# Rescheduling the early residual and gate work inside the expert loop: second token tile, pair fetches and final-gain load

A Trainium2 kernel in raw Bass, reviewed for correctness before it was run.

## The reference

~~~python
import math
import jax, jax.numpy as jnp
from jax import lax
import numpy as np
D_MODEL = 1024
BATCH = 1
SEQ = 512
DEPTH = 1
D_MIX = D_MODEL
D_POOL = D_MIX // 2
POOL_WINDOWS = (2, 4, 8, 16)
N_POOL_GROUPS = len(POOL_WINDOWS)
POOL_GROUP = D_POOL // N_POOL_GROUPS
D_SSM = D_MIX - D_POOL
SSM_GROUP = 16
N_SSM_GROUPS = D_SSM // SSM_GROUP
SSM_STATE = 64
N_DIR = 2
DT_MIN = 0.001
DT_MAX = 0.1
N_EXPERT_GROUPS = 4
EXPERTS_PER_GROUP = 8
TOP_K_IN_GROUP = 2
D_EXPERT = D_MODEL // 4
D_PLE = 256
RMS_EPS = 1e-6
kernel_name = 'hymba_pool_s5_hmoe_block'
F32 = jnp.float32
def rmsnorm(x, g):
    xf = x.astype(F32)
    y = xf * lax.rsqrt(jnp.mean(xf * xf, axis=-1, keepdims=True) + RMS_EPS)
    return (y * g.astype(F32)).astype(x.dtype)
def centred_window_mean(x, w):
    s = x.shape[1]
    xf = x.astype(F32)
    cs = jnp.concatenate([jnp.zeros_like(xf[:, :1]), jnp.cumsum(xf, axis=1)], axis=1)
    t = jnp.arange(s)
    lo = jnp.clip(t - w // 2, 0, s)
    hi = jnp.clip(t - w // 2 + w, 0, s)
    total = jnp.take(cs, hi, axis=1) - jnp.take(cs, lo, axis=1)
    return total / (hi - lo).astype(F32)[None, :, None]
def pool_mixer(u, pool_w, pool_scale):
    outs = []
    for gi, w in enumerate(POOL_WINDOWS):
        ug = u[..., gi * POOL_GROUP:(gi + 1) * POOL_GROUP]
        diff = (centred_window_mean(ug, w) - ug.astype(F32)).astype(u.dtype)
        outs.append(diff @ pool_w[gi])
    return jnp.concatenate(outs, axis=-1) * pool_scale
def ssm_scan_direction(u_c, lam_bar, b_bar, c):
    bu = jnp.einsum('bsgc,gnc->bsgn', u_c, b_bar)
    a = jnp.broadcast_to(lam_bar, bu.shape)
    def combine(left, right):
        a_l, b_l = left
        a_r, b_r = right
        return a_l * a_r, a_r * b_l + b_r
    _, states = lax.associative_scan(combine, (a, bu), axis=1)
    return jnp.einsum('bsgn,gcn->bsgc', states, c).real
def ssm_mixer(u, a_re, a_im, log_dt, b_re, b_im, c_re, c_im, d, glu_w, glu_b):
    bsz, s, _ = u.shape
    uf = u.astype(F32)
    u_c = uf.reshape(bsz, s, N_SSM_GROUPS, SSM_GROUP).astype(jnp.complex64)
    y = uf * d.astype(F32)
    for di in range(N_DIR):
        lam = lax.complex(a_re[di].astype(F32), a_im[di].astype(F32))
        dt = jnp.exp(log_dt[di].astype(F32))[:, None]
        lam_bar = jnp.exp(lam * dt)
        b_bar = ((lam_bar - 1.0) / lam)[..., None] * lax.complex(b_re[di].astype(F32), b_im[di].astype(F32))
        c = lax.complex(c_re[di].astype(F32), c_im[di].astype(F32))
        if di == 0:
            yd = ssm_scan_direction(u_c, lam_bar, b_bar, c)
        else:
            yd = jnp.flip(ssm_scan_direction(jnp.flip(u_c, axis=1), lam_bar, b_bar, c), axis=1)
        y = y + yd.reshape(bsz, s, D_SSM)
    z = jax.nn.gelu(y)
    gate = jax.nn.sigmoid(z @ glu_w.astype(F32) + glu_b.astype(F32))
    return (z * gate).astype(u.dtype)
def hierarchical_moe(v, grp_w, grp_b, exp_w, exp_b, w_gate, w_up, w_down):
    bsz, s, dm = v.shape
    t = v.reshape(-1, dm)
    tf = t.astype(F32)
    grp_prob = jax.nn.softmax(tf @ grp_w.astype(F32) + grp_b.astype(F32), axis=-1)
    grp_p, grp_idx = lax.top_k(grp_prob, 1)
    exp_logits = jnp.einsum('td,gde->tge', tf, exp_w.astype(F32)) + exp_b.astype(F32)
    sel_logits = jnp.take_along_axis(exp_logits, grp_idx[:, :, None], axis=1)[:, 0]
    exp_prob = jax.nn.softmax(sel_logits, axis=-1)
    top_w, top_idx = lax.top_k(exp_prob, TOP_K_IN_GROUP)
    top_w = top_w / jnp.sum(top_w, axis=-1, keepdims=True)
    exp_comb = jnp.sum(jax.nn.one_hot(top_idx, EXPERTS_PER_GROUP, dtype=F32) * top_w[..., None], axis=1)
    combine = jax.nn.one_hot(grp_idx[:, 0], N_EXPERT_GROUPS, dtype=F32)[:, :, None] * (grp_p * exp_comb)[:, None, :]
    out = jnp.zeros((t.shape[0], dm), F32)
    for g in range(N_EXPERT_GROUPS):
        hg = jax.nn.silu(jnp.einsum('td,edf->tef', t, w_gate[g])) * jnp.einsum('td,edf->tef', t, w_up[g])
        hg = hg * combine[:, g, :, None].astype(hg.dtype)
        out = out + jnp.einsum('tef,efd->td', hg, w_down[g]).astype(F32)
    return out.astype(v.dtype).reshape(bsz, s, dm)
def setup_inputs(seed: int = 0) -> dict:
    key = jax.random.key(seed)
    ks = jax.random.split(key, 32)
    L = DEPTH
    G, N, C = N_SSM_GROUPS, SSM_STATE, SSM_GROUP
    GE, E, F = N_EXPERT_GROUPS, EXPERTS_PER_GROUP, D_EXPERT
    nrm = lambda k, shape, scale: jax.random.normal(k, shape, F32) * scale
    a_im_base = jnp.pi * jnp.arange(N, dtype=F32)
    return {
        'x': jax.random.normal(ks[0], (BATCH, SEQ, D_MODEL), F32),
        'p': jax.random.normal(ks[1], (DEPTH, BATCH, SEQ, D_PLE), F32),
        'g_mix': 1.0 + nrm(ks[2], (L, D_MODEL), 0.05),
        'w_in': nrm(ks[3], (L, D_MODEL, D_MIX), D_MODEL ** -0.5),
        'pool_w': nrm(ks[4], (L, N_POOL_GROUPS, POOL_GROUP, POOL_GROUP), POOL_GROUP ** -0.5),
        'pool_scale': 1.0 + nrm(ks[5], (L, D_POOL), 0.05),
        'ssm_a_re': -0.5 + nrm(ks[6], (L, N_DIR, G, N), 0.01),
        'ssm_a_im': a_im_base + nrm(ks[7], (L, N_DIR, G, N), 0.01),
        'ssm_log_dt': jax.random.uniform(ks[8], (L, N_DIR, G), F32, math.log(DT_MIN), math.log(DT_MAX)),
        'ssm_b_re': nrm(ks[9], (L, N_DIR, G, N, C), (2 * C) ** -0.5),
        'ssm_b_im': nrm(ks[10], (L, N_DIR, G, N, C), (2 * C) ** -0.5),
        'ssm_c_re': nrm(ks[11], (L, N_DIR, G, C, N), 0.5),
        'ssm_c_im': nrm(ks[12], (L, N_DIR, G, C, N), 0.5),
        'ssm_d': nrm(ks[13], (L, D_SSM), 1.0),
        'glu_w': nrm(ks[14], (L, D_SSM, D_SSM), D_SSM ** -0.5),
        'glu_b': nrm(ks[15], (L, D_SSM), 0.02),
        'w_out': nrm(ks[16], (L, D_MIX, D_MODEL), D_MIX ** -0.5),
        'g_ffn': 1.0 + nrm(ks[17], (L, D_MODEL), 0.05),
        'router_grp_w': nrm(ks[18], (L, D_MODEL, GE), D_MODEL ** -0.5),
        'router_grp_b': nrm(ks[19], (L, GE), 0.01),
        'router_exp_w': nrm(ks[20], (L, GE, D_MODEL, E), D_MODEL ** -0.5),
        'router_exp_b': nrm(ks[21], (L, GE, E), 0.01),
        'exp_w_gate': nrm(ks[22], (L, GE, E, D_MODEL, F), D_MODEL ** -0.5),
        'exp_w_up': nrm(ks[23], (L, GE, E, D_MODEL, F), D_MODEL ** -0.5),
        'exp_w_down': nrm(ks[24], (L, GE, E, F, D_MODEL), F ** -0.5),
        'g_ple': 1.0 + nrm(ks[25], (L, D_MODEL), 0.05),
        'ple_gate_w': nrm(ks[26], (L, D_MODEL, D_MODEL), D_MODEL ** -0.5),
        'ple_gate_b': nrm(ks[27], (L, D_MODEL), 0.02),
        'ple_proj_w': nrm(ks[28], (L, D_PLE, D_MODEL), D_PLE ** -0.5),
        'g_final': 1.0 + nrm(ks[29], (D_MODEL,), 0.05),
    }
def reference(x, p, g_mix, w_in, pool_w, pool_scale, ssm_a_re, ssm_a_im, ssm_log_dt,
              ssm_b_re, ssm_b_im, ssm_c_re, ssm_c_im, ssm_d, glu_w, glu_b, w_out,
              g_ffn, router_grp_w, router_grp_b, router_exp_w, router_exp_b,
              exp_w_gate, exp_w_up, exp_w_down, g_ple, ple_gate_w, ple_gate_b,
              ple_proj_w, g_final):
    h = x
    for i in range(DEPTH):
        u = rmsnorm(h, g_mix[i])
        z = u @ w_in[i]
        a = pool_mixer(z[..., :D_POOL], pool_w[i], pool_scale[i])
        s = ssm_mixer(z[..., D_POOL:], ssm_a_re[i], ssm_a_im[i], ssm_log_dt[i],
                      ssm_b_re[i], ssm_b_im[i], ssm_c_re[i], ssm_c_im[i], ssm_d[i],
                      glu_w[i], glu_b[i])
        h = h + jnp.concatenate([a, s], axis=-1) @ w_out[i]
        h = h + hierarchical_moe(rmsnorm(h, g_ffn[i]), router_grp_w[i], router_grp_b[i],
                                 router_exp_w[i], router_exp_b[i], exp_w_gate[i],
                                 exp_w_up[i], exp_w_down[i])
        gate = jax.nn.sigmoid(rmsnorm(h, g_ple[i]) @ ple_gate_w[i] + ple_gate_b[i])
        h = h + gate * (p[i] @ ple_proj_w[i])
    return rmsnorm(h, g_final)
_drawn_inputs = setup_inputs
def setup_inputs(seed=0):
    import zlib
    import numpy as np
    out = dict(_drawn_inputs(seed))
    spreads = {}
    factors = {'ssm_a_re': 200.0,
     'glu_b': 17.111,
     'router_grp_b': 6.151,
     'router_exp_b': 5.533,
     'g_ple': 7.125,
     'ple_gate_b': 44.974,
     'ssm_a_im': 2.733,
     'ssm_b_re': 2.979,
     'ssm_b_im': 2.879,
     'ssm_c_im': 2.823}
    for name, (base, spread) in spreads.items():
        noise = np.random.default_rng([zlib.crc32(name.encode()), seed]).standard_normal(out[name].shape)
        drawn = base * np.exp(spread * noise) if base else spread * noise
        out[name] = __import__('jax').numpy.asarray(drawn.astype(out[name].dtype))
    for name, factor in factors.items():
        out[name] = (out[name] * factor).astype(out[name].dtype)
    return out
~~~

## The kernel before

This version passed the check below.

Parts that the change does not touch are left out, as marked.

~~~python
from contextlib import ExitStack
import concourse.bass as bass
import numpy as np
from concourse import mybir
ALU = mybir.AluOpType
ACT = mybir.ActivationFunctionType
AX = mybir.AxisListType
F32 = mybir.dt.float32
I32 = mybir.dt.int32
P = 128
T = 512
DM = 1024
NT = T // P
KC = DM // P
DP = 512
WINDOWS = (2, 4, 8, 16)
PAD = 8
PW_ = T + 2 * PAD
G = 32
CH = 16
NS = 64
L = 8
NCH = T // L
GB = 8
NB = G // GB
NG = 4
NEG = 8
NE = NG * NEG
DE = 256
DPLE = 256
EPS = 1e-6
CAP = 64
HALF = CAP // 2
FIRST, HIGH, LOW = 8, 16, 8
NU = FIRST + HIGH + LOW // 2
SORTED = HIGH + LOW
EARLY = 3
REDONE = 2
DOUBLE = (12, 16, 20, 24)
SINGLE = tuple(u for u in range(FIRST, NU) if u not in DOUBLE)
DONE = (12, 17, 23)
ROUNDS = T // CAP
PIECE = 2048
NPIECE = 22
LOADS = 8
YBUF = 3
XBUF = 2
TWO_PI = 6.283185307179586
PI_LO = 3.1415925
# ... lines 50 to 52 left out
ROUND = 12582912.0
EMPTY = 2 * T
def constants():
# ... lines 56 to 59 left out
    for i, w in enumerate(WINDOWS):
        for k in range(PAD):
            edge[i, 0, k] = w / (min(k - w // 2 + w, T) - max(k - w // 2, 0))
            t = T - PAD + k
            edge[i, 1, k] = w / (min(t - w // 2 + w, T) - max(t - w // 2, 0))
    edge = np.broadcast_to(edge.reshape(1, -1), (P, 64))
    count = np.broadcast_to(np.arange(P, dtype=np.float32), (P, P))
# ... lines 67 to 71 left out
    unit = [SINGLE[r] if r < HIGH else DOUBLE[(r - HIGH) // 2] for r in range(SORTED)]
    part = np.broadcast_to(np.array([sum(u > d for d in DONE) for u in unit], np.float32), (P, SORTED))
    return np.ascontiguousarray(np.concatenate([ident, tri, ones, edge, lower, pair, half, tie, count, part], 1),
                                np.float32)
C_ID, C_TRI, C_ONE, C_EDGE, C_LOW, C_PAIR, C_HALF, C_TIE, C_NUM, C_PART, C_END = (
# ... lines 77 to 96 left out
def build(nc, A, out):
    ctx = ExitStack()
    with ctx:
        def sb(name, width, dt=F32):
            return ctx.enter_context(nc.sbuf_tensor(name, [P, width], dt))
        def sem(name):
            return ctx.enter_context(nc.semaphore(name))
        def scratch(name, shape, dt=F32):
            return nc.dram_tensor(name, shape, dt, kind="Internal").ap()
        ALL = (0, P)
        FWD, BWD = (0, NS), (NS, P)
# ... lines 108 to 133 left out
        bank = [ctx.enter_context(nc.psum_tensor(f"bank{k}", [P, 512], F32)) for k in range(8)]
        V_MIX, V_FFN, V_PLE, V_POOL, V_D, V_GLU, V_FB = 0, 8, 36, 24, 28, 32, 44
# ... lines 136 to 140 left out
        M_PART, M_FOLD = 1536, 1536 + 3 * P
        R_CW, R_CWN = 0, 4608
        R_U = 9216
        R_BB, R_BBI = R_U + 2048, R_U + 2048 + 528
        R_CL = R_BB + 1056
        R_W = R_CL + 1024
        R_T = R_W + 2048
        R_X = R_T + 4096
        R_CRAW = R_CW
        R_K = R_W
        R_PW = R_T
        R_PC = R_PW + 18 * G
        R_CS, R_CD = R_PC + 27 * G, R_PC + 27 * G + 512
        R_TMP = R_CD + 512
        R_GLU = R_T
        R_Y = R_U
        R_YC = R_X
        R_ZG = R_X + 2048
        R_LAM = R_X
        R_BRAW = R_X + 2560
        assert R_TMP + 1152 <= R_X and R_X + 65 * 64 <= 12 * PIECE
        B_KB, KB = 0, 48
        M_WT, M_XO, M_XN = 0, 0, 0
        M_PT, M_PW = 4096, 4096 + 2 * PW_
        M_XT, M_SG, M_HT, M_Y, M_XG = 0, 2048, 2304, 2560, 4096
        Z_SSM, Z_POOL = 0, NB * T
        RW_TF, RW_KEY, RW_POS, RW_HOT, RW_NUM, RW_MOST, RW_AUX, RW_TOK = 0, 32, 56, 64, 96, 97, 112, 256
        RW_LOWS, RW_LOW, RW_E, RW_LAST, RW_X, RW_G, RW_N, RW_W, RW_P = 98, 128, 160, 176, 180, 200, 220, 224, 240
        RW_LACK, RW_FLAG, RW_SRC, RW_PA = 244, 247, 64, 264
        RW_AHEAD, RW_TOP, RW_RANK, RW_STEP = 99, 100, 108, 109
        PS_LOW, PS_POS = 256, 304
        Q = {"oh": M_XG, "X1": M_XT + DM}
# ... lines 173 to 196 left out
        FIN_IN = PPW_IN + 16
# ... lines 198 to 225 left out
        d4_done, ex_done, mask_done, rank_ps, place_done, tbl_ps, slot_done, tbl_filled, tbl_set, idx_done = (
            sem(n) for n in ("d4_done", "ex_done", "mask_done", "rank_ps", "place_done", "tbl_ps", "slot_done",
                             "tbl_filled", "tbl_set", "idx_done"))
        ppt_ps, ppt_sb, pp_ps, pp_done = sem("ppt_ps"), sem("ppt_sb"), sem("pp_ps"), sem("pp_done")
        xg_ready = [sem(f"xg_ready{k}") for k in range(XBUF)]
        ys_stored = [sem(f"ys_stored{k}") for k in range(YBUF)]
        xT_ps, xT_sb, gu_ps, sg_sb, hg_sb, hT_ps, hT_sb, dn_ps, dn_sb = (
            sem(n) for n in ("xT_ps", "xT_sb", "gu_ps", "sg_sb", "hg_sb", "hT_ps", "hT_sb", "dn_ps", "dn_sb"))
        sort_ps, sort_sb, aux_moved = sem("sort_ps"), sem("sort_sb"), sem("aux_moved")
        COUNTED, ORDERED, PERMUTED, PLACED = 1, 2, 3, 4
        HOT, LISTED, TURNED, CLASSED, AUX, INVERTED, SPREAD = 1, 2, 3, 6, 12, 13, 13 + 2 * (NT - EARLY)
        AUX_STORED, AUX_BACK, SLOTS_BACK = 16 * (1 + NT), 16 * (1 + NT + 1), 16 * (1 + NT + 3)
        o_w, o_tbl, o_idx, o_xg, o_st, o_turn = (sem("o_" + n) for n in ("w", "tbl", "idx", "xg", "st", "turn"))
        eps_set, p_in = sem("eps_set"), sem("p_in")
        ld_pairs = [sem(f"ld_pairs{t}") for t in range(NT)]
        comb, gate_ps, gate_in, gate_sb, gated, fin_done = (
            sem(n) for n in ("comb", "gate_ps", "gate_in", "gate_sb", "gated", "fin_done"))
        stored, half_root = sem("stored"), sem("half_root")
        again_dve, again_pe, again_act, again_in = scan_b, k_ps, zw_done, tbl_set
        AGAIN_DVE, AGAIN_PE, AGAIN_ACT, AGAIN_IN = NCH - 2, 6, 4, 16 * 2 * NT
        DVE_TILE, PE_TILE, ACT_TILE = 11, 4, 4
        ident = at(cst, ALL, C_ID, [[1, P]])
        ident32 = at(cst, (0, 32), C_ID, [[1, 32]])
        B_PIN, B_TMP, B_WT = 2, 3, 4
        E_BANK = (6, 6, 6, 4)
        PS_A2, PS_T1, PS_T2 = 0, 4 * G, 6 * G
        K_BANK = (2, 1, 6, 7, 4, 5)
        Y_BANK, A_BANK, P_BANK = (0, 1, 2, 4), (5, 6, 7), (2, 4, 2, 4)
        YT_BANK, G_BANK = (3, 0, 5, 1), (2, 4, 7, 6)
        XO_CUT = (0, 12, 24, 36, 48, 58, NCH)
        ZP_ORDER, M_ORDER = (3, 2, 1, 0), (0, 2, 1, 3)
        def y_split(b):
            return (at(ring, ALL, R_Y + b // 2 * 2 * T + b % 2 * 4 * CH, [[CH, 4], [P, L], [1, CH]]),
                    at(bank[Y_BANK[b]], ALL, 0, [[P, 4], [CH, L], [1, CH]]))
        def es_rows(b, half, col, n):
            if b < 3:
                return at(moe, ALL, M_PT + half * 512 + col, [[1, n]])
            return at(zbuf, ALL, Z_POOL + half * PW_ + PAD + col, [[1, n]])
        PP_BANK = (0, 6)
        P_ROWS, P_PROJ = 12, {13: (0, 1, 2), 15: (3, 4, 5), 17: (6, 7)}
        P_LAST = max(P_PROJ)
        T_BANK, GT_BANK = ((0, 6), (0, 6), (6, 7), (4, 5)), ((7, 0), (7, 0), (6, 7), (4, 5))
        EARLY_AT, FETCHED_AT, ROWS_AT = (19, 23, 27), (16, 19, 24), (14, 17, 22, 25)
        H_BANK, LOG_BANK = (0, 2, 4, 2), (1, 3, 5, 2)
        ROOT3, ROOT4 = (5, 6, 7, 10), (8, 9, 11, 12)
        def members(u):
            return 2 if u in DOUBLE else 1
        def early_pieces(u):
            return [(u, k, i) for k in (0, 1) for i in range(members(u))]
        def late_pieces(u):
            return [(u, 2, i) for i in range(members(u))]
        ORDER = early_pieces(0) + [x for u in range(NU - 1) for x in early_pieces(u + 1) + late_pieces(u)] + late_pieces(NU - 1)
        SPOT, AFTER = list(range(NPIECE)), [None] * NPIECE
        KEPT = {10: 5, 11: 5, 16: 12, 17: 12, 0: 13, 1: 13, 2: 13, 3: 13, 18: 14, 5: 16, 20: 18, 4: 24, 19: 22, 21: 26}
        for q in range(3 * NE):
            if len(SPOT) < 3 * NE and ORDER[len(SPOT)][0] <= KEPT.get(SPOT[q], NU):
                SPOT.append(SPOT[q])
                AFTER.append(q)
        def place(u, k):
            found = []
            for n in range(members(u)):
                i = SPOT[ORDER.index((u, k, n))]
                found.append((ring, i * PIECE) if i < 12 else (big, (i - 12) * PIECE) if i < 16 else
                             (zbuf, (i - 16) * PIECE) if i < 18 else (h, (i - 18) * PIECE) if i < 20 else (ut, (i - 20) * PIECE))
            return (found * 2)[:2]
        def landed(u, per):
            return 16 * per * sum(members(v) for v in range(u % LOADS, u + 1, LOADS))
        G_LOAD, PPW_LOAD = (64, 66), 34
        E_PPW, E_PIN, E_PPT = 10 * PIECE, 11 * PIECE, 11 * PIECE + NT * DPLE
        NA = NT - 1
        E_WPLE = (0, 2 * PIECE)
        O_SLOT, O_Y = 6 * PIECE, (NU - 3) % YBUF
        E_BP, E_GF = E_PIN, E_PIN + DM
        def pairs_at(t):
            return ((ring, 5 * PIECE), (ring, 10 * PIECE), (ring, 4 * PIECE), (ut, 0))[t]
        def out_at(t, col, width):
            return at(pairs_at(t)[0], ALL, pairs_at(t)[1] + col, [[1, width]])
# ... lines 303 to 313 left out
        def stores(e):
            return 16 * (e // YBUF)
        x_d = A["x"].rearrange("b s d -> (b s) d")
        wg_d = A["exp_w_gate"].rearrange("l g e d f -> (l g e) d f")
# ... lines 318 to 478 left out
        def _(act):
# ... lines 480 to 710 left out
            def y_out(e):
                act.wait_ge(dn_ps, e + 1)
                least(act, ys_stored[e % YBUF], stores(e))
                copy(at(moe, ALL, M_Y + e % YBUF * 512, [[1, 512]]), bank[4 + e % 2][:, :], dn_sb)
            def p_rows_out():
                act.wait_ge(ppt_ps, 1)
                for j in range(2):
                    copy(at(ring, ALL, E_PPT + j * T, [[1, T]]), bank[PP_BANK[j]][:, :], ppt_sb)
            def pp_out(n):
                act.wait_ge(pp_ps, n + 1)
                copy(at(zbuf, ALL, n * 512, [[1, 512]]), bank[PP_BANK[n % 2]][:, :], pp_done)
            def root(ss, rs, t, count):
                mean_root(at(h, ALL, t * DM, [[1, DM]]), sg_at(2 * t, DM), ss, t, ss_done)
                act.wait_ge(ss_done, NT + count)
                act.activation(at(small, ALL, rs + t, [[1, 1]]), at(small, ALL, ss + t, [[1, 1]]), ACT.Sqrt,
                               bias=at(small, ALL, S_EPS, [[1, 1]]), scale=1.0 / DM).then_inc(rms_root, 1)
            def sigmoid(n):
                act.wait_ge(gate_in, n + 1)
                act.activation(sg_at(n), sg_at(n), ACT.Sigmoid).then_inc(gate_sb, 1)
            def norm3(t):
                act.wait_ge(comb, combined_rows(t, 1))
                root(S_SS3, S_RS3, t, ROOT3[t])
            silu(0)
            for e in range(NU):
                for n in P_PROJ.get(e, ()):
                    pp_out(n)
                if e + 1 < NU:
                    silu(e + 1)
                if e == P_ROWS:
                    p_rows_out()
                    act.dma_start(at(ring, ALL, E_BP, [[1, DM]]), dr(A["ple_gate_b"], 0, [[0, P], [1, DM]])
                                  ).then_inc(ld_bias, 16)
                if e == 0:
                    act.wait_ge(slot_done, 1)
                y_out(e)
                if e == P_LAST:
                    act.wait_ge(pp_ps, 2 * NT)
                    act.dma_start(at(ring, ALL, E_GF, [[1, DM]]), dr(A["g_final"], 0, [[0, P], [1, DM]])
                                  ).then_inc(ld_fin, 16)
                if e == 18:
                    norm3(0)
                if e == 20:
                    sigmoid(0)
                    sigmoid(1)
                if e == 22:
                    norm3(1)
                if e == 24:
                    sigmoid(2)
                    sigmoid(3)
                if e == 26:
                    norm3(2)
            act.wait_ge(sort_sb, AUX)
            with act.If(most(act) > CAP):
                act.wait_ge(dn_sb, NU)
                with act.Fori(0, ROUNDS) as r:
                    with act.Fori(0, NE) as e:
                        turn = act.snap(r * NE + e + 1)
                        count = act.snap(turn + NU)
                        act.wait_ge(gu_ps, count)
                        act.activation(at(moe, (0, CAP), M_SG, [[1, DE]]), at(bank[1], (0, CAP), 0, [[1, DE]]),
                                       ACT.Silu).then_inc(sg_sb, 1)
                        act.wait_ge(dn_ps, count)
                        copy(at(moe, ALL, M_Y + O_Y * 512, [[1, 512]]), bank[4][:, :], dn_sb)
                for t in range(EARLY):
                    done = AGAIN_DVE + t * DVE_TILE
                    act.wait_ge(again_dve, done + 6)
                    mean_root(at(h, ALL, t * DM, [[1, DM]]), sg_at(2 * t, DM), S_SS3, t, again_act)
                    act.wait_ge(again_act, AGAIN_ACT + t * ACT_TILE + 1)
                    act.activation(at(small, ALL, S_RS3 + t, [[1, 1]]), at(small, ALL, S_SS3 + t, [[1, 1]]), ACT.Sqrt,
                                   bias=at(small, ALL, S_EPS, [[1, 1]]), scale=1.0 / DM).then_inc(again_act, 1)
                    for n in range(2 if t < REDONE else 0):
                        act.wait_ge(again_dve, done + 10 + n)
                        act.activation(sg_at(2 * t + n), sg_at(2 * t + n), ACT.Sigmoid).then_inc(again_act, 1)
            with act.Else():
                pass
            warm(1)
            def norm4(t):
                act.wait_ge(gated, 2 * (t + 1))
                root(S_SS4, S_RS4, t, ROOT4[t])
            def square_half(n, col):
                act.wait_ge(gated, n + 1)
# ... lines 792 to 794 left out
            norm4(1)
            norm3(NT - 1)
            sigmoid(4)
            sigmoid(5)
# ... lines 799 to 810 left out
        def _(dve):
# ... lines 812 to 845 left out
            seq(dve.scalar_tensor_tensor(lam(5), lam(6), -TP3, lam(5), ALU.mult, ALU.add))
            dve.tensor_scalar(lam(7), lam(5), PI_LO, -PI_LO, ALU.min, ALU.max).then_inc(lam_red, 1)
            seq(tt(lam(10), are, are, ALU.mult))
            seq(tt(lam(11), aim, aim, ALU.mult))
# ... lines 850 to 1008 left out
            def cv(off, dims):
                return at(cst, ALL, off, dims)
            def peak(o, i, op=ALU.max):
                seq(dve.tensor_reduce(o, i, AX.X, op))
            def pick(o, a, b, c, op0, op1):
# ... lines 1014 to 1135 left out
            peak(qv("r1", [[1, 2 * NT]]), qv("pa", [[NE, 2 * NT], [1, NE]]), ALU.add)
            own.do(dve.tensor_reduce(at(rw, ALL, RW_MOST, [[1, 1]]), at(bank[5], ALL, NT * NE, [[1, NE]]), AX.X, ALU.max))
            def x_out(k, signal, rows=0, gain=V_FFN):
                for n in range(2):
# ... lines 1140 to 1156 left out
            own.settle()
            seq(dve.max(by_expert(RW_TOP, LOW), key))
            own.do(pick(key, key, by_expert(RW_TOP + LOW - 1, 1), ahead, ALU.is_lt, ALU.mult))
            own.do(dve.tensor_scalar(by_expert(RW_RANK, 1), by_expert(RW_TOP + LOW - 1, 1), by_expert(RW_POS, 1), 0.0, ALU.add,
# ... lines 1161 to 1183 left out
            def order():
# ... lines 1185 to 1188 left out
                own.do(pick(at(rw, (0, 1), RW_FLAG, [[1, 1]]), at(rw, (0, 1), RW_FLAG, [[1, 1]]), CAP / HALF,
                            at(rw, (0, 1), RW_MOST, [[1, 1]]), ALU.mult, ALU.max))
                dve.tensor_copy(at(logit, (0, NE), 0, [[1, P]]), at(bank[7], (0, NE), P, [[1, P]])).then_inc(sort_sb, 1)
            def permuted():
                dve.wait_ge(sort_ps, PERMUTED)
                seq(dve.tensor_scalar(at(tblw, ALL, FIRST, [[1, NU - FIRST]]), bank[7][:, 0:NU - FIRST], float(EMPTY), 0.0,
                                      ALU.add, ALU.max))
                indices(FIRST, NU - FIRST)
            def classes():
# ... lines 1198 to 1202 left out
            def positions():
# ... lines 1204 to 1227 left out
                own.do(tt(at(rw, (0, 1), RW_LACK, [[1, 2]]), at(rw, (0, 1), RW_LACK, [[1, 2]]),
                          at(rw, (0, 1), RW_LACK + 2, [[1, 2]]), ALU.max))
                seq(tt(col(RW_W, NT + rows), col(RW_W, NT + rows), col(RW_X, NT + rows), ALU.mult))
                own.do(tt(at(flag, (0, 1), 0, [[1, 1]]), at(rw, (0, 1), RW_LACK, [[1, 1]]),
                          at(rw, (0, 1), RW_LACK + 1, [[1, 1]]), ALU.max))
                peak(col(RW_P), at(rw, ALL, RW_W, [[1, NT], [NT, EARLY + 1]]), ALU.add)
                dve.tensor_copy(pos_i[:, :], col(RW_P)).then_inc(sort_sb, 1)
# ... lines 1235 to 1259 left out
            def step_hidden(e):
                dve.wait_ge(sg_sb, e + 1)
                least(dve, hT_ps, e)
                hidden(bank[1 + e % 2], hg_sb)
            def step(e, between=None):
                if e != 1:
                    step_hidden(e)
# ... lines 1267 to 1314 left out
            def pairs_added(t):
                dve.wait_ge(ld_pairs[t], 32)
                for n in range(2):
                    pair_added(t, n, 0).then_inc(comb, 1)
# ... lines 1319 to 1329 left out
                    dve.wait_ge(comb, paired(t, n) + 2)
                    dve.scalar_tensor_tensor(hv, hv, scale_at(t, 0), bank[T_BANK[t][n]][:, :], ALU.mult, ALU.add
                                             ).then_inc(comb, 1)
            def gained(t, n):
                return tt(at(ut, ALL, t * DM + n * 512, [[P, 4], [1, P]]), at(bank[T_BANK[t][n]], ALL, 0, [[P, 4], [1, P]]),
                          at(vec, ALL, V_PLE + 4 * n, [[1, 4], [0, P]]), ALU.mult)
            def turned_g_ple(t):
                for n in range(2):
                    dve.wait_ge(turned_ps, KC + 1 + NT + 2 * t + n + 1)
                    gained(t, n).then_inc(ut_done, 1)
            def root3(t):
                inverse(S_RS3 + t, 1, NT + ROOT3[t])
            def gate_row(n):
                return dve.scalar_tensor_tensor(sg_at(n), bank[GT_BANK[n // 2][n % 2]][:, :], at(small, ALL, S_RS3 + n // 2, [[1, 1]]),
                                                at(ring, ALL, E_BP + n % 2 * 512, [[1, 512]]), ALU.mult, ALU.add)
            def gate(n):
                dve.wait_ge(gate_ps, n + 1)
                gate_row(n).then_inc(gate_in, 1)
            def gated_sum(n):
                sg, hv = sg_at(n), at(h, ALL, n * 512, [[1, 512]])
                dve.wait_ge(gate_sb, n + 1)
                seq(tt(sg, sg, at(zbuf, ALL, n * 512, [[1, 512]]), ALU.mult))
                tt(hv, hv, sg, ALU.add).then_inc(gated, 1)
            def scaled(t, col, width):
                return dve.scalar_tensor_tensor(out_at(t, col, width), at(h, ALL, t * DM + col, [[1, width]]),
                                                at(small, ALL, S_RS4 + t, [[1, 1]]), at(ring, ALL, E_GF + col, [[1, width]]),
                                                ALU.mult, ALU.mult)
            def root4(t):
                inverse(S_RS4 + t, 1, NT + ROOT4[t])
            def final(t):
                if t == 0:
                    dve.wait_ge(ld_fin, FIN_IN)
                scaled(t, 0, DM).then_inc(fin_done, 1)
            for e in range(NU):
                step(e, {20: 1, 24: 3}.get(e))
                if e == 2:
                    positions()
                if e == 9:
                    inverted()
                if e == 18:
                    early_sum(0)
                if e == 19:
                    turned_g_ple(0)
                    root3(0)
                    dve.wait_ge(ld_bias, BIAS_IN)
                    gate(0)
                if e == 22:
                    early_sum(1)
                if e == 23:
                    turned_g_ple(1)
                    root3(1)
                    gate(2)
                if e == 26:
                    early_sum(2)
            turned_g_ple(2)
            root3(2)
            with dve.If(most(dve) > CAP):
                with dve.Fori(0, ROUNDS) as r:
                    with dve.Fori(0, NE) as e:
                        turn = dve.snap(r * NE + e + 1)
                        twice = dve.snap(turn * 32)
                        count = dve.snap(turn + NU)
                        rows_count = dve.snap(turn * 2 + NU)
                        dve.wait_ge(o_tbl, twice)
                        tokens(at(gidx_o, ALL, 0, [[1, 1]]), at(tblw, ALL, e, [[1, 1]]), o_idx)
                        half_rows(at(sidx_o, ALL, 0, [[1, 1]]), at(tblw, ALL, e, [[1, 1]]), o_idx)
                        dve.wait_ge(xT_ps, rows_count)
                        x_out(0, xT_sb)
                        dve.wait_ge(sg_sb, count)
                        hidden(bank[1], hg_sb)
                        dve.wait_ge(hT_ps, count)
                        dve.tensor_copy(at(moe, ALL, M_HT, [[1, P]]), bank[3][:, 0:P]).then_inc(hT_sb, 1)
                dve.wait_ge(again_in, AGAIN_IN + 32 * EARLY)
                again = Chain(dve, again_dve)
                again.n = AGAIN_DVE
                for t in range(EARLY):
                    for n in range(2):
                        for k in range(2):
                            again.do(pair_added(t, n, k))
                            again.settle()
                    for n in range(2):
                        again.do(scaled_sum(t, n))
                    for n in range(2):
# ... lines 1413 to 1445 left out
        def _(pool):
# ... lines 1447 to 1473 left out
            for b in range(NB):
# ... lines 1475 to 1487 left out
                pool.wait_ge(cw_built, b + 1)
            for step, i in enumerate(ZP_ORDER):
                w = WINDOWS[i]
                pool.wait_ge(zw_done, step + 1)
                z = Z_POOL + i * PW_
                src, base, n, k = ring, R_BB + step % 2 * PW_, 1, 0
                own.settle()
                while n < w:
# ... lines 1496 to 1507 left out
                pool.tensor_tensor(zi, at(moe, ALL, mean, [[1, T]]), zi, ALU.subtract).then_inc(diff_done, 1)
                pool.wait_ge(diff_done, step + 1)
            for n in range(2 * NT):
                pool.wait_ge(wo0_sb, n + 1)
# ... lines 1512 to 1536 left out
            def gather(q):
                least(pool, xT_ps, 2 * (q - XBUF + 1))
                least(pool, xg_ready[q % XBUF], (q - 1) // XBUF * 16)
                rows_in(q % XBUF, gidx_all[:, q:q + 1], xg_ready[q % XBUF])
            def scatter(e):
                pool.wait_ge(dn_sb, e + 1)
                least(pool, ys_stored[e % YBUF], stores(e))
                rows_out(e % YBUF, sidx_all[:, e:e + 1], ys_stored[e % YBUF])
            def fetch(t, done):
                home, off = pairs_at(t)
                by_place(at(home, ALL, off, [[1, 2 * DM]]), pair_rows, t, done)
            def by_place(o, rows, t, done):
                pool.indirect_dma_start(o, None, rows, bass.IndirectOffsetOnAxis(ap=inv_i[:, t:t + 1], axis=0),
                                        bounds_check=T - 1, oob_is_err=False).then_inc(done, 16)
            def fetch_rows(t, done):
                by_place(at(h, ALL, t * DM, [[1, DM]]), v_d, t, done)
            def give(rows, index, last, t, col, width):
                pool.indirect_dma_start(rows, bass.IndirectOffsetOnAxis(ap=index, axis=0), out_at(t, col, width), None,
                                        bounds_check=last, oob_is_err=False).then_inc(stored, 16)
            def by_position(t):
                pool.indirect_dma_start(posaux_d, bass.IndirectOffsetOnAxis(ap=pos_i[:, t:t + 1], axis=0),
                                        at(rw, ALL, RW_SRC + 4 * t, [[1, 4]]), None,
                                        bounds_check=T - 1, oob_is_err=False).then_inc(aux_moved, 16)
            def slot_scale(i):
                pool.indirect_dma_start(at(wslot, ALL, 2 * i, [[1, 2]]), None, aux_d,
                                        bass.IndirectOffsetOnAxis(ap=tblw[:, NU - 2 + i:NU - 1 + i], axis=0),
                                        bounds_check=2 * T - 1, oob_is_err=False).then_inc(aux_moved, 16)
            gather(1)
            pool.wait_ge(tbl_ps, 1)
            seq(pool.memset(at(moe, ALL, M_XG, [[1, DM]]), 0.0))
            gather(2)
            pool.wait_ge(idx_done, 6)
            pool.wait_ge(slot_done, 1)
            for e in range(NU - 2):
                scatter(e)
                if e % 2 == 0 and e // 2 + XBUF + 1 < NU // 2:
                    gather(e // 2 + XBUF + 1)
                if e == 3:
                    pool.wait_ge(sort_sb, AUX)
                    pool.dma_start(dr(aux_d, 0, [[4, P], [4 * P, NT], [1, 4]]), at(rw, ALL, RW_AUX, [[4, NT], [1, 4]])
                                   ).then_inc(aux_moved, 16)
                    by_position(0)
                if e == 4:
                    by_position(1)
                    by_position(2)
                if e == 5:
                    by_position(3)
                if e == 6:
                    pool.wait_ge(aux_moved, AUX_STORED)
                    pool.dma_start(at(rw, ALL, RW_PA, [[4, NT], [1, 4]]), dr(posaux_d, 0, [[4, P], [4 * P, NT], [1, 4]])
                                   ).then_inc(aux_moved, 16)
                if e == 9:
                    pool.wait_ge(sort_sb, INVERTED)
                    pool.wait_ge(gu_ps, 5)
                    for t in range(NT):
                        pool.indirect_dma_start(at(ring, ALL, E_PIN + t * DPLE, [[1, DPLE]]), None, p_d,
                                                bass.IndirectOffsetOnAxis(ap=inv_i[:, t:t + 1], axis=0),
                                                bounds_check=T - 1, oob_is_err=False).then_inc(p_in, 16)
                if e == 11:
                    slot_scale(0)
                    slot_scale(1)
                for t in range(EARLY):
                    if e == FETCHED_AT[t]:
                        for k in range(YBUF):
                            pool.wait_ge(ys_stored[k], 16 * len(range(k, DONE[t] + 1, YBUF)))
                        if t == 1:
                            pool.wait_ge(pp_ps, 2 * NT)
                        fetch(t, ld_pairs[t])
                if e in ROWS_AT:
                    fetch_rows(ROWS_AT.index(e), ld_pairs[ROWS_AT.index(e)])
            for k in range(YBUF):
                pool.wait_ge(ys_stored[k], 16 * len(range(k, NU - 2, YBUF)))
            def note(k):
                return pool.tensor_tensor(at(fill, (0, 1), 4 + k, [[1, 1]]), at(fill, (0, 1), 0, [[1, 1]]),
                                          at(fill, (0, 1), 1, [[1, 1]]), ALU.add)
            with pool.If(most(pool) > CAP):
                pool.wait_ge(slot_done, 1)
                for c in range(2 * NT):
                    pool.indirect_dma_start(tbl_d, bass.IndirectOffsetOnAxis(ap=slot_i[:, c:c + 1], axis=0),
                                            pair_i[:, c:c + 1], None).then_inc(tbl_set, 16)
                pool.wait_ge(tbl_set, 16 * 2 * NT)
                note(3).then_inc(o_turn, 1)
                with pool.Fori(0, ROUNDS) as r:
                    with pool.Fori(0, NE) as e:
                        turn = pool.snap(r * NE + e + 1)
                        dma16 = pool.snap(turn * 16)
                        both = pool.snap(turn * 2)
                        count = pool.snap(turn + NU)
                        place = pool.snap(r * (CAP * NE))
                        pool.wait_ge(o_turn, turn)
                        for k in range(2):
                            pool.dma_start(at(tblw, (k * CAP, (k + 1) * CAP), 0, [[1, NE]]),
                                           dr(tbl_d, place, [[NE, CAP], [1, NE]])).then_inc(o_tbl, 16)
                        pool.wait_ge(o_idx, both)
                        note(0)
                        rows_in(0, gidx_o[:, 0:1], o_xg)
                        pool.wait_ge(dn_sb, count)
                        note(1)
                        rows_out(O_Y, sidx_o[:, 0:1], o_st)
                        pool.wait_ge(o_st, dma16)
                        note(2).then_inc(o_turn, 1)
                for x in (NU - 2, NU - 1):
                    pool.memset(at(moe, ALL, M_Y + x % YBUF * 512, [[1, 512]]), 0.0).then_inc(o_turn, 1)
                pool.wait_ge(gate_sb, 2 * REDONE)
                pool.wait_ge(gate_ps, 2 * EARLY)
                pool.wait_ge(rms_root, NT + ROOT3[REDONE])
                for t in range(EARLY):
                    fetch(t, again_in)
                    fetch_rows(t, again_in)
                pool.wait_ge(again_act, AGAIN_ACT + REDONE * ACT_TILE + 2)
            with pool.Else():
                pass
            pool.wait_ge(gate_ps, 2 * REDONE)
            fetch(3, ld_pairs[3])
            def gated_sum(n):
                sg, hv = sg_at(n), at(h, ALL, n * 512, [[1, 512]])
# ... lines 1653 to 1661 left out
        def _(pe):
# ... lines 1663 to 1854 left out
            def y_turned(m):
# ... lines 1856 to 1863 left out
                last.then_inc(yt_ps, 1)
            pe.wait_ge(xo_fwd, len(XO_CUT) - 1)
            pe.wait_ge(xo_bwd, len(XO_CUT) - 1)
            for b in range(NB):
                y_rows(b)
# ... lines 1869 to 2016 left out
            def proj(e, n):
# ... lines 2018 to 2021 left out
                for j in range(2):
                    got = mm(bank[PP_BANK[n % 2]][:, :], rv(E_PPT + j * T + t * P, P),
                             rv(E_PPW + j * DM + half * 512, 512), j == 0, j == 1)
                got.then_inc(pp_ps, 1)
            def combined(t):
                pe.wait_ge(sort_sb, SPREAD)
                pe.wait_ge(dn_sb, NU)
                for n in range(2):
                    parts = (n * CAP, (n + 1) * CAP)
                    for i, x in enumerate((NU - 2, NU - 1)):
                        got = mm(bank[T_BANK[t][n]][:, :], spread_at(i, t, parts), at(moe, parts, M_Y + x % YBUF * 512, [[1, 512]]),
                                 i == 0, i == 1, True)
                    got.then_inc(cmb_ps, 1)
# ... lines 2035 to 2102 left out
            def early_turned(t):
                pe.wait_ge(xT_sb, min(EARLY_AT[t] + 3, NU))
                if t == 0:
                    pe.wait_ge(pp_done, 2 * NT)
# ... lines 2107 to 2117 left out
            for e in range(1, NU):
                if e > 1:
                    h_step(e)
                if e in EARLY_AT:
                    early_turned(EARLY_AT.index(e))
                    pe.wait_ge(ld_wple, WPLE_IN)
                    gate(2 * EARLY_AT.index(e))
                if e % 2 == 0 and e + 2 < NU:
                    if e == P_ROWS + 2:
                        pe.wait_ge(ppt_sb, 2)
                    if e - 1 in P_PROJ:
                        pe.wait_ge(pp_done, P_PROJ[e - 1][-1] + 1)
                    if e - 1 in EARLY_AT:
                        pe.wait_ge(gate_in, 2 * EARLY_AT.index(e - 1) + 2)
                    x_step(e // 2 + 1)
                for n in P_PROJ.get(e, ()):
                    proj(e, n)
                if e + 1 < NU:
# ... lines 2136 to 2140 left out
                down_step(e)
                if e in EARLY_AT:
                    pe.wait_ge(ld_wple1, WPLE1_IN)
                    gate(2 * EARLY_AT.index(e) + 1)
            pe.wait_ge(slot_done, 1)
            pe.wait_ge(sort_sb, AUX)
# ... lines 2147 to 2181 left out
_INS = ["x", "p", "g_mix", "w_in", "pool_w", "pool_scale", "ssm_a_re", "ssm_a_im", "ssm_log_dt", "ssm_b_re",
# ... lines 2183 to 2185 left out
def kernel(**inputs):
# ... lines 2187 to 2192 left out
    for name, value in given.items():
        a = np.ascontiguousarray(value)
        arrays[f"in_{name}_dram"] = a
        aps[name] = nc.dram_tensor(f"in_{name}_dram", a.shape, mybir.dt.from_np(a.dtype), kind="ExternalInput").ap()
    out = nc.dram_tensor("out_0_dram", (1, T, DM), F32, kind="ExternalOutput").ap()
# ... lines 2198 to 2201 left out
~~~

## The change

The change brings the second early token tile forward by two expert units, so that its pair sum, transpose, gate projection and sigmoid run around units 20 to 22 instead of 22 to 24. To have the rows in time, the GpSimd queue issues each pair fetch at the top of its unit, ahead of that unit's scatter, instead of at the end. The load of the final norm gain moves from unit 17 to unit 25, where it is still early enough for its reader. The aim is to spread the tail work more evenly under the expert matmuls.

~~~diff
--- before.py
+++ after.py
@@ -262,11 +262,10 @@
                 return at(moe, ALL, M_PT + half * 512 + col, [[1, n]])
             return at(zbuf, ALL, Z_POOL + half * PW_ + PAD + col, [[1, n]])
         PP_BANK = (0, 6)
         P_ROWS, P_PROJ = 12, {13: (0, 1, 2), 15: (3, 4, 5), 17: (6, 7)}
-        P_LAST = max(P_PROJ)
         T_BANK, GT_BANK = ((0, 6), (0, 6), (6, 7), (4, 5)), ((7, 0), (7, 0), (6, 7), (4, 5))
-        EARLY_AT, FETCHED_AT, ROWS_AT = (19, 23, 27), (16, 19, 24), (14, 17, 22, 25)
+        EARLY_AT, FETCHED_AT, ROWS_AT = (19, 21, 27), (16, 19, 24), (14, 17, 22, 25)
         H_BANK, LOG_BANK = (0, 2, 4, 2), (1, 3, 5, 2)
         ROOT3, ROOT4 = (5, 6, 7, 10), (8, 9, 11, 12)
         def members(u):
             return 2 if u in DOUBLE else 1
@@ -742,20 +741,20 @@
                                   ).then_inc(ld_bias, 16)
                 if e == 0:
                     act.wait_ge(slot_done, 1)
                 y_out(e)
-                if e == P_LAST:
+                if e == 25:
                     act.wait_ge(pp_ps, 2 * NT)
                     act.dma_start(at(ring, ALL, E_GF, [[1, DM]]), dr(A["g_final"], 0, [[0, P], [1, DM]])
                                   ).then_inc(ld_fin, 16)
                 if e == 18:
                     norm3(0)
                 if e == 20:
                     sigmoid(0)
                     sigmoid(1)
+                if e == 20:
+                    norm3(1)
                 if e == 22:
-                    norm3(1)
-                if e == 24:
                     sigmoid(2)
                     sigmoid(3)
                 if e == 26:
                     norm3(2)
@@ -1360,9 +1359,9 @@
                 if t == 0:
                     dve.wait_ge(ld_fin, FIN_IN)
                 scaled(t, 0, DM).then_inc(fin_done, 1)
             for e in range(NU):
-                step(e, {20: 1, 24: 3}.get(e))
+                step(e, {20: 1, 22: 3}.get(e))
                 if e == 2:
                     positions()
                 if e == 9:
                     inverted()
@@ -1372,11 +1371,11 @@
                     turned_g_ple(0)
                     root3(0)
                     dve.wait_ge(ld_bias, BIAS_IN)
                     gate(0)
-                if e == 22:
+                if e == 20:
                     early_sum(1)
-                if e == 23:
+                if e == 21:
                     turned_g_ple(1)
                     root3(1)
                     gate(2)
                 if e == 26:
@@ -1567,8 +1566,15 @@
             gather(2)
             pool.wait_ge(idx_done, 6)
             pool.wait_ge(slot_done, 1)
             for e in range(NU - 2):
+                for t in range(EARLY):
+                    if e == FETCHED_AT[t]:
+                        for k in range(YBUF):
+                            pool.wait_ge(ys_stored[k], 16 * len(range(k, DONE[t] + 1, YBUF)))
+                        if t == 1:
+                            pool.wait_ge(pp_ps, 2 * NT)
+                        fetch(t, ld_pairs[t])
                 scatter(e)
                 if e % 2 == 0 and e // 2 + XBUF + 1 < NU // 2:
                     gather(e // 2 + XBUF + 1)
                 if e == 3:
@@ -1594,15 +1600,8 @@
                                                 bounds_check=T - 1, oob_is_err=False).then_inc(p_in, 16)
                 if e == 11:
                     slot_scale(0)
                     slot_scale(1)
-                for t in range(EARLY):
-                    if e == FETCHED_AT[t]:
-                        for k in range(YBUF):
-                            pool.wait_ge(ys_stored[k], 16 * len(range(k, DONE[t] + 1, YBUF)))
-                        if t == 1:
-                            pool.wait_ge(pp_ps, 2 * NT)
-                        fetch(t, ld_pairs[t])
                 if e in ROWS_AT:
                     fetch_rows(ROWS_AT.index(e), ld_pairs[ROWS_AT.index(e)])
             for k in range(YBUF):
                 pool.wait_ge(ys_stored[k], 16 * len(range(k, NU - 2, YBUF)))
~~~

## The check

The check is the build for the chip, then a run in the instruction-level simulator with its race detector on. The run must end, and the outputs must be finite and agree with the reference within bounds. The ways it can end:

A. it passes
B. a data race: two accesses to the same memory (SBUF, PSUM or DRAM) that nothing orders, a PSUM bank conflict among them
C. a semaphore race: a wait that different increments can meet, or an increment or clear that is not ordered with a wait and can change what the wait sees
D. deadlock or hang: instructions wait on each other for ever, whether the build finds the cycle, the simulator stops, or the run times out
E. NaN or inf turns up in an output or on the way
F. wrong values: finite, but they differ from the reference by more than the check allows
G. a read of memory that was never written or still holds another tile's data, or an access out of bounds
H. the build refuses the kernel: no space, an operand or instruction that the hardware rules do not allow, or a check of the builder such as low-precision accumulation
I. the chip stops the program with an error

## The review, before the run

**Engine schedule for tile 1.** The new places copy tile 0's pattern two units later.
- DVE runs `early_sum(1)` after step 20, `gate(2)` after step 21, and `gate(3)` through `{20: 1, 22: 3}`.
- PE runs `early_turned(1)` at 21 and waits `gate_in >= 4` before `x_step(12)` at 22.
- ACT runs `norm3(1)` at 20 after `sigmoid(1)`, and `sigmoid(2)` and `sigmoid(3)` at 22.
- The order of `comb`, `ss_done`, `rms_root`, `gate_in` and `gate_sb` increments is unchanged, so the `ROOT3` counts still hold.

**Banks 0, 6 and 7.** `early_turned(1)` waits `xT_sb >= 24`. That covers units 22 and 23, which `x_step(11)` wrote at PE unit 20. Tile 0's gate results are read before that, through `gate_in >= 2`. Safe.

**Deadlock.** `early_sum(1)` needs `ld_pairs[1] >= 32`. `fetch_rows(1)` is issued at 17. `fetch(1)` now needs only the scatters through 18, stores through 17 and `pp_ps >= 8`. None of these depends on DVE beyond step 20. No cycle found.

**Store counts.** `fetch(0)` wants 80, 64, 64 on `ys_stored`, `fetch(1)` wants 96 on each, and `fetch(2)` wants 128 on each. Any later scatter on the same slot has itself waited for the earlier total. The waits are unambiguous, and the pair rows in DRAM are complete.

**Final gain.** `E_GF` overlays `E_PPT`. The wait `pp_ps >= 2 * NT` remains, and `final(0)` waits `FIN_IN`. Safe.

**Destination of the pair fetches.** This deserves the least trust. `fetch` waits for stores, but for tiles 0 and 2 it has no wait of its own on the weights previously held at its destination. That ordering came from position: the fetch followed `scatter(e)`, which waits `dn_sb >= e + 1`, so unit e's down matmul had finished. Now only `scatter(e - 1)` precedes it.

The spot allocation shows whether this matters:
- Tile 1 goes to ring piece 10. Its `KEPT` is 5, and `pp_ps` guards the later `E_PPW` use. Safe.
- Tile 2 goes to ring piece 4, with `KEPT` 24. Following `SPOT`, piece 4 carries order entries 4, 26, 44, 57, 69 and 79. Entry 79 is the down weight of unit 22. `scatter(23)` has waited `dn_sb >= 24`, so it is safe.
- Tile 0 goes to ring piece 5, with `KEPT` 16. Piece 5 carries order entries 5, 27, 45 and 58. Entries 57 and 58 are `late_pieces(16)`, since unit 16 is in `DOUBLE`. At q = 45 the allocator tests `16 <= 16` and appends, so piece 5 holds `(16, 2, 1)`, the second member's down weights.

`fetch(0)` writes `2 * DM` = 2048 columns at `5 * PIECE`, exactly that piece. At GpSimd unit 16 the last relevant wait is `dn_sb >= 16` from `scatter(15)`, which proves only that unit 15's down matmul is done. The last gather before it, `gather(10)` at unit 14, waits `xT_ps >= 18`, which says nothing about unit 16's down step. The `ys_stored` waits stop at unit 12.

PE's `down_step(16)` read, and the weight DMA that filled the piece, are therefore unordered with the fetch's write. In the old order `dn_sb >= 17` closed this. The Trainium skill's "DMA: Bandwidth & Descriptors" says that order between DMAs comes from waiting on completion semaphores, not from shared queues, so issue order cannot repair it.

The bytes would probably also be wrong in practice, because the fetch can land before unit 16's down matmul. The race detector should report the unordered pair first.

**Shapes, dtypes, numerics.** No operand or arithmetic changes.

Chances: A 8%, B 82%, C 2%, D 3%, E 1%, F 3%, G 1%, H 0%, I 0%.

Forecast: B

## The result

The version failed with a data race.

~~~text
RaceCondition: Single-core race (core 0)
WRITE(ring) without proper synchronization with prior op WRITE(ring) that updates down_ready0 to 64, but this WRITE only waited on down_ready0 >= 32. Both are SDMA packets (numbered per (queue, engine) ring, over the whole run, in the order their producers registered them): prior is packets on HWDGE queue of SP (qSPDynamicHW) engines 0,1,2,3,4,5,6,7,8,9,10,11,12,13,14,15 (#143 on engine 0); current is packets on SWDGE queue 0 (qPoolDynamic) engines 0,1,2,3,4,5,6,7,8,9,10,11,12,13,14,15 (#44 on engine 0): different DMA queues, and nothing but a waited semaphore orders packets across queues. Rem [cut]
Prior Instruction I-416 :  SP DMACopy wait:S[gu_ps]>=15 out=[dt.float32@ring_set+10240:[[24576, 128], [1, 2048]], R64[SP_bcreg0_lo:SP_bcreg0_hi]] in=[dt.float32@in_exp_w_down_dram_set:R[SP_tmp_387][[2048, 128], [1, 2048]], R64[SP_bcreg0_lo:SP_bcreg0_hi]] queue=qSPDynamicHW mode=Copy oob_is_err=True cce_op=AluOpType.bypass single_packet=False ant_dge_precooked=True  update:S[down_ready0]+=16
Current Instruction I-3060 :  PL DMACopy out=[dt.float32@ring_set+10240:[[24576, 128], [1, 2048]]] in=[dt.float32@pairs_d_set:[[2048, 512], [1, 2048]], dt.int32@inv_i_set:[[4, 128], [1, 1]], R[Pool_val_511_3058]] queue=qPoolDynamic mode=Copy oob_is_err=False cce_op=AluOpType.bypass single_packet=False ant_dge_precooked=False  update:S[ld_pairs0]+=16
~~~

## The repair

A later version passed the same check. Against the failing version:

~~~diff
--- before.py
+++ after.py
@@ -269,19 +269,19 @@
         ROOT3, ROOT4 = (5, 6, 7, 10), (8, 9, 11, 12)
         def members(u):
             return 2 if u in DOUBLE else 1
         def early_pieces(u):
             return [(u, k, i) for k in (0, 1) for i in range(members(u))]
         def late_pieces(u):
             return [(u, 2, i) for i in range(members(u))]
         ORDER = early_pieces(0) + [x for u in range(NU - 1) for x in early_pieces(u + 1) + late_pieces(u)] + late_pieces(NU - 1)
         SPOT, AFTER = list(range(NPIECE)), [None] * NPIECE
-        KEPT = {10: 5, 11: 5, 16: 12, 17: 12, 0: 13, 1: 13, 2: 13, 3: 13, 18: 14, 5: 16, 20: 18, 4: 24, 19: 22, 21: 26}
+        KEPT = {10: 5, 11: 5, 16: 12, 17: 12, 0: 13, 1: 13, 2: 13, 3: 13, 18: 14, 5: 16, 20: 18, 4: 23, 19: 22, 21: 26}
         for q in range(3 * NE):
             if len(SPOT) < 3 * NE and ORDER[len(SPOT)][0] <= KEPT.get(SPOT[q], NU):
                 SPOT.append(SPOT[q])
                 AFTER.append(q)
         def place(u, k):
             found = []
             for n in range(members(u)):
                 i = SPOT[ORDER.index((u, k, n))]
                 found.append((ring, i * PIECE) if i < 12 else (big, (i - 12) * PIECE) if i < 16 else
@@ -1561,25 +1561,22 @@
                                         bass.IndirectOffsetOnAxis(ap=tblw[:, NU - 2 + i:NU - 1 + i], axis=0),
                                         bounds_check=2 * T - 1, oob_is_err=False).then_inc(aux_moved, 16)
             gather(1)
             pool.wait_ge(tbl_ps, 1)
             seq(pool.memset(at(moe, ALL, M_XG, [[1, DM]]), 0.0))
             gather(2)
             pool.wait_ge(idx_done, 6)
             pool.wait_ge(slot_done, 1)
             for e in range(NU - 2):
-                for t in range(EARLY):
-                    if e == FETCHED_AT[t]:
-                        for k in range(YBUF):
-                            pool.wait_ge(ys_stored[k], 16 * len(range(k, DONE[t] + 1, YBUF)))
-                        if t == 1:
-                            pool.wait_ge(pp_ps, 2 * NT)
-                        fetch(t, ld_pairs[t])
+                if e == FETCHED_AT[REDONE]:
+                    for k in range(YBUF):
+                        pool.wait_ge(ys_stored[k], 16 * len(range(k, DONE[REDONE] + 1, YBUF)))
+                    fetch(REDONE, ld_pairs[REDONE])
                 scatter(e)
                 if e % 2 == 0 and e // 2 + XBUF + 1 < NU // 2:
                     gather(e // 2 + XBUF + 1)
                 if e == 3:
                     pool.wait_ge(sort_sb, AUX)
                     pool.dma_start(dr(aux_d, 0, [[4, P], [4 * P, NT], [1, 4]]), at(rw, ALL, RW_AUX, [[4, NT], [1, 4]])
                                    ).then_inc(aux_moved, 16)
                     by_position(0)
                 if e == 4:
@@ -1595,18 +1592,25 @@
                     pool.wait_ge(sort_sb, INVERTED)
                     pool.wait_ge(gu_ps, 5)
                     for t in range(NT):
                         pool.indirect_dma_start(at(ring, ALL, E_PIN + t * DPLE, [[1, DPLE]]), None, p_d,
                                                 bass.IndirectOffsetOnAxis(ap=inv_i[:, t:t + 1], axis=0),
                                                 bounds_check=T - 1, oob_is_err=False).then_inc(p_in, 16)
                 if e == 11:
                     slot_scale(0)
                     slot_scale(1)
+                for t in range(REDONE):
+                    if e == FETCHED_AT[t]:
+                        for k in range(YBUF):
+                            pool.wait_ge(ys_stored[k], 16 * len(range(k, DONE[t] + 1, YBUF)))
+                        if t == 1:
+                            pool.wait_ge(pp_ps, 2 * NT)
+                        fetch(t, ld_pairs[t])
                 if e in ROWS_AT:
                     fetch_rows(ROWS_AT.index(e), ld_pairs[ROWS_AT.index(e)])
             for k in range(YBUF):
                 pool.wait_ge(ys_stored[k], 16 * len(range(k, NU - 2, YBUF)))
             def note(k):
                 return pool.tensor_tensor(at(fill, (0, 1), 4 + k, [[1, 1]]), at(fill, (0, 1), 0, [[1, 1]]),
                                           at(fill, (0, 1), 1, [[1, 1]]), ALU.add)
             with pool.If(most(pool) > CAP):
                 pool.wait_ge(slot_done, 1)
~~~

## Which parts matter

Each of these was run through the same check:

- only the part of the repair at lines 278 to 278 (from `KEPT = {10: 5, 11: 5, 16: 12, 17: 12, 0: 13, 1: 13, 2: 13, 3: 13, 18: `) of the failing version: failed with a data race, as before
- only the part of the repair at lines 1570 to 1576 (from `for t in range(EARLY):`) of the failing version: deadlocked ("DeadlockException: Deadlock detected! / simulate(): machine quiescent with 15 timeline(s) still parked — deadlock: /   core 0 I-1108: parked on DeviceAcquire { device: Engine { engine: Activation, component: WAIT_STAGE }, role: OTHER, parts: DeviceParts { mask: 65535, mode: 0 } }")
- only the part of the repair at lines 1604 to 1604 (from `if e in ROWS_AT:`) of the failing version: failed with a data race, as before
- the repair without its part at lines 278 to 278 (from `KEPT = {10: 5, 11: 5, 16: 12, 17: 12, 0: 13, 1: 13, 2: 13, 3: 13, 18: `) of the failing version: passed the check
- the repair without its part at lines 1570 to 1576 (from `for t in range(EARLY):`) of the failing version: failed with a data race, as before
- the repair without its part at lines 1604 to 1604 (from `if e in ROWS_AT:`) of the failing version: deadlocked ("DeadlockException: Deadlock detected! / simulate(): machine quiescent with 15 timeline(s) still parked — deadlock: /   core 0 I-1108: parked on DeviceAcquire { device: Engine { engine: Activation, component: WAIT_STAGE }, role: OTHER, parts: DeviceParts { mask: 65535, mode: 0 } }")

## Why

**The fault.** The change moved this block from below `scatter(e)` to above it:

`if e == FETCHED_AT[t]:` … `fetch(t, ld_pairs[t])`

For tile 0 the wait inside the block covers only `ys_stored`, that is, the rows that the fetch reads. The destination had been guarded by position: the fetch followed `scatter(e)`, whose first line is `pool.wait_ge(dn_sb, e + 1)`.

**The destination.** `fetch(0)` runs at trip 16 and writes `2 * DM` = 2048 columns at `(ring, 5 * PIECE)`. In elements this is `ring_set+10240`, the address of both instructions in the message.

Running the `SPOT` loop gives the occupants of piece 5 as order entries 5, 27, 45 and 58.
- Entry 45 is `(14, 1, 0)`.
- Entry 58 is `(16, 2, 1)`, the down weights of unit 16's second member. It is admitted because `KEPT` for piece 5 is 16.

**The message, counted out.**
- Entry 58 follows entry 45, a gate/up piece of unit 14, so its load waits `gu_ps >= 15`. The prior instruction shows exactly that wait, with `in_exp_w_down_dram_set` as its source.
- Unit 16 uses `down_ready0`, since 16 % 8 = 0. `landed(16, 1)` is 16 × (1 + 1 + 2) = 64, the value in the message.
- At the top of trip 16, GpSimd's newest down wait is `dn_sb >= 16`, from `scatter(15)`. That proves units 0 to 15. Of these, units 0 and 8 use `down_ready0`, so 16 × 2 = 32 is known, which is the message's ">= 32".

The weight load and the pair fetch are therefore two unordered writes to one piece. The read of that piece by unit 16's down matmul is also not ordered before the fetch.

**The repair.** Two parts are needed together.
- Lines 1570 to 1576 take tiles 0 and 1 out of the block above `scatter(e)`.
- The insertion at line 1604 puts them back below it.

`fetch(0)` then follows `dn_sb >= 17`. By then unit 16's down product has been copied out, so its weights have landed and been read. This is a real ordering and cures the fault.

**What the partial runs show.**
- The insertion alone leaves the early `fetch(0)` in place and still races.
- The removal alone deadlocks. The GpSimd loop then never issues `fetch(0)`, so `ld_pairs[0]` gets only the 16 of `fetch_rows(0)`. Later in DVE's code, `early_sum(0)` stands after `step(18)`. Its body is left out; `pairs_added` waits for 32. That wait lacks an increment nobody issues. ACT's `norm3(0)` at trip 18 waits on `comb` in turn. The printout does not say which line the parked Activation instruction is.
- The `KEPT` edit, `4: 24` to `4: 23`, does nothing. Piece 4's entries belong to units 0, 9, 14, 16, 19 and 22, and the next candidate belongs to unit 26, so both limits give the same allocation. Alone it races; without it the repair passes.

**Unrelated.** Tile 2's fetch stays above the scatter in the passing version. Piece 4's last occupant is unit 22, and `scatter(23)` has already waited `dn_sb >= 24`. Tile 1's new schedule and the later `E_GF` load also stay.

**Not settled.** No run moves `fetch(0)` back alone. By the allocation and `pp_ps >= 2 * NT`, `fetch(1)` could have stayed above its scatter (not run).

## On a chip

Yes, it could do harm: the Trainium skill's "DMA: Bandwidth & Descriptors" says that only a waited completion semaphore orders two DMAs, whatever their queues. Pair rows could replace unit 16's down weights before the matmul reads them, or late weights could land on the pair rows, giving wrong sums with no error. How often the timing would allow this is not shown.

## The review in hindsight

The review was right, in both the letter and the place. The deciding step was to run the allocator for each fetch destination instead of trusting the fetch's own waits: "At q = 45 the allocator tests `16 <= 16` and appends, so piece 5 holds `(16, 2, 1)`". It set this against "`dn_sb >= 16` from `scatter(15)`", one short of the 17 that the old position gave.

Its clearance of tile 2 holds too: the passing version keeps that fetch above the scatter. Its statement that piece 4 ends with unit 22 also explains why the `KEPT` edit in the repair changes nothing.

It named both the matmul read and the weight DMA as unordered with the fetch. The tool reported the second pair. The `down_ready0` figures of 64 and 32 could have been computed from `landed` as well, but nothing hung on them.

## What to carry to other kernels

When an operation moves across a wait in the same queue, list every hazard that the wait closed by position, and check the destination's last reader and last writer as well as the source. Where buffers come from an allocation table, run the table for each destination: here one limit with equality put a live weight piece under one fetch of three. The moved item has to follow a semaphore value that covers the last occupant, and one unit of difference in the count is enough to race.
